# A change to a kernel

A Trainium2 kernel in raw Bass. Each change is traced through the code before it is run; then its result is given, and at the end why.

## The inputs

From the reference program:

~~~python
D_MODEL = 1024
BATCH = 1
SEQ = 256
DEPTH = 2
N_A = DEPTH // 2
N_B = DEPTH - N_A
N_DENSE = (DEPTH + 1) // 2
N_MOE = DEPTH // 2
GLA_HEADS = 4
GLA_DK = D_MODEL // 2 // GLA_HEADS
GLA_DV = D_MODEL // GLA_HEADS
GLA_QK = GLA_HEADS * GLA_DK
GLA_V = GLA_HEADS * GLA_DV
GLA_GATE_RANK = 16
GLA_GATE_NORM = 16.0
GLA_CHUNK = 64
GLA_IN = 2 * GLA_QK + GLA_V + GLA_GATE_RANK + GLA_V
SB_HEADS = 8
SB_HEAD_DIM = D_MODEL // SB_HEADS
SB_BLOCK = 128
FFN_DIM = 2816
N_EXPERTS = 8
TOP_K = 2
EXPERT_DIM = 3584
RMS_EPS = 1e-6
CTX_LEN = 256
GRID_W = 64
N_EVEN = (DEPTH + 1) // 2
N_ODD = DEPTH // 2
A_GROUPS = 4
A_GROUP_DIM = 128
A_WIDTH = A_GROUPS * A_GROUP_DIM
A_CHUNK = 128
B_HEADS = 4
B_HEAD_DIM = 128
B_WIDTH = B_HEADS * B_HEAD_DIM
B_CONV = 3
GDN_CHUNK = 64
AB_SPLITS = (A_WIDTH, 2 * A_WIDTH, 2 * A_WIDTH + 3 * B_WIDTH, 2 * A_WIDTH + 4 * B_WIDTH,
             2 * A_WIDTH + 4 * B_WIDTH + 2 * B_HEADS)
AB_IN = 2 * A_WIDTH + 4 * B_WIDTH + 4 * B_HEADS
C_HEADS = 8
def setup_inputs(seed=0):
    out = dict(first_inputs(seed))
    for name, value in second_inputs(seed + 1).items():
        if name != "x":
            out[name + "_2"] = value
    return out
def setup_inputs(seed=0):
    import zlib
    import numpy as np
    out = dict(_drawn_inputs(seed))
    spreads = {}
    factors = {'ada_b_2': 2.747,
     'norm1_g_2': 4.412,
     'norm2_g_2': 3.21,
     'a_ln_g_2': 8.0,
     'a_ln_b_2': 24.552,
     'b_norm_g_2': 8.0,
     'mla_q_norm_g_2': 8.0,
     'mla_kv_norm_g_2': 8.0,
     'final_g_2': 8.034}
    for name, (base, spread) in spreads.items():
        noise = np.random.default_rng([zlib.crc32(name.encode()), seed]).standard_normal(out[name].shape)
        drawn = base * np.exp(spread * noise) if base else spread * noise
        out[name] = __import__('jax').numpy.asarray(drawn.astype(out[name].dtype))
    for name, factor in factors.items():
        out[name] = (out[name] * factor).astype(out[name].dtype)
    return out
~~~

## The kernel

This version passes the check below. Parts that the changes do not touch are left out, as marked.

~~~python
from contextlib import ExitStack
import numpy as np
import concourse.bass as bass
from concourse import mybir
F32 = mybir.dt.float32
U32 = mybir.dt.uint32
ALU = mybir.AluOpType
ACT = mybir.ActivationFunctionType
AXX = mybir.AxisListType.X
P = 128
D = 1024
KT = D // P
SEQ = 256
TT = SEQ // P
TILE = 2048
RING = 7
# ... lines 17 to 19 left out
EXPERTS = 8
F_MOE = 3584 // P
TILES = 547
# ... lines 23 to 29 stand in the diff
BANKS_CONV = [0, 1, 2, 0, 1, 2, 1]
def since(pattern, s):
    n = len(pattern)
    return next(d for d in range(1, n + 1) if pattern[(s - d) % n] == pattern[s])
class Done:
    def __init__(self, sem, chain):
        self.sem, self.n, self.chain = sem, 0, chain
# ... lines 37 to 41 left out
def build(nc, stream, params, where, out):
    order = []
    n_tiles = stream.shape[0]
    width = params.shape[1]
    with ExitStack() as ctx:
# ... lines 47 to 50 left out
        ring = sb("ring", [P, RING, TILE])
        par = sb("par", [P, width])
        h = sb("h", [P, TT, D])
        cx = sb("cx", [P, TT, D])
        hT = sb("hT", [P, KT, 2 * SEQ])
        ARENA = 19968
        arena = sb("arena", [P, ARENA])
        ada = sb("ada", [P, 2, 48, 2])
        small = sb("small", [P, 512])
        ps = ctx.enter_context(nc.psum_tensor("ps", [P, 8, 512], F32))
# ... lines 61 to 66 left out
        tile_used = Done(sem("tile_used"), chain)
        pe_done = Done(sem("pe_done"), chain)
        act_done = Done(sem("act_done"), chain)
        dve_done = Done(sem("dve_done"), chain)
        pool_done = Done(sem("pool_done"), chain)
# ... lines 72 to 86 left out
        def link(eng, done, ins):
            eng.wait_ge(done.sem, done.by(ins))
        def c(name, a=0, b=None):
            off, n = where[name]
            return par[:, off + a:off + (n if b is None else b)]
        cur = [0]
        def reset(at=0):
            cur[0] = at
# ... lines 95 to 104 left out
        ident, ones = c("ident"), c("ones")
        block = ctx.enter_context(nc.Block())
# ... lines 107 to 115 left out
        def load_turns(sp, first, end):
            with sp.Fori(first, end) as turn:
                for s in range(RING):
                    sp.wait_ge(tile_used.sem, turn * RING + (s - RING + 1))
                    sp.dma_start(ring[:, s, :], stream[turn * RING + s]).then_inc(landed[s], 16)
        def weights(pe, kind=None):
# ... lines 122 to 132 left out
        def feature_tile(banks, src, tok0, ntok, kind=None):
# ... lines 134 to 147 left out
        def token_rows(banks, src, tok0, ktiles, cols=512, kper=4, kind=None):
# ... lines 149 to 160 left out
            return tile_used.n
        def inverse_root(pool, out_, in_):
            link(pool, pool_done, nc.gpsimd.tensor_tensor(out_, in_, half_pow[:, 0:in_.shape[1]], ALU.pow))
# ... lines 164 to 195 stand in the diff
                        pe.wait_ge(dve_done.sem, dve_done.n)
                        for j in range(4):
                            last = nc.tensor.transpose(ps[:, b, j * P:j * P + P],
# ... lines 199 to 205 stand in the diff
                        for dst, gain, shift in outs:
                            for j in range(4):
# ... lines 208 to 218 left out
        def copy_bank(b, dst, cols=slice(0, 512)):
            @block.vector
            def _(dve):
                dve.wait_ge(tile_used.sem, tile_used.n)
                dve.wait_ge(pe_done.sem, pe_done.n) if pe_done.n else None
                dve_done.by(nc.vector.tensor_copy(dst, ps[:, b, cols]))
                freed[b] = [(dve_done, dve_done.n)]
        def add_rows(banks, x, half, gate=None, scratch=None):
            @block.vector
            def _(dve):
                dve.wait_ge(tile_used.sem, tile_used.n)
                for n, b in enumerate(banks):
                    xs = x(n)[:, half * 512:half * 512 + 512]
# ... lines 232 to 238 left out
        def settle():
            @block.tensor
            def _(pe):
                after_all(pe)
        half_pow = small[:, 496:512]
        @block.scalar
        def _(act):
            for t in range(TT):
                act.dma_start(h[:, t, :], out["x"][t * P:t * P + P, :]).then_inc(x_in, 16)
        @block.gpsimd
        def _(pool):
            pool_done.by(nc.gpsimd.memset(half_pow, -0.5))
        for eng in (block.tensor, block.scalar, block.vector, block.gpsimd):
            @eng
            def _(e):
                e.wait_ge(params_in, 16)
                e.wait_ge(x_in, 16 * TT)
        @block.scalar
        def _(act):
            link(act, act_done, nc.scalar.activation(c("cond"), c("cond"), ACT.Silu))
# ... lines 259 to 280 left out
                def _(dve):
                    after_all(dve)
                    dve_done.by(nc.vector.tensor_copy(arow[:, n % 2, :], ps[0:2, 7, :]))
                yield
            @block.tensor
            def _(pe):
                after_all(pe)
                spread(pe, 23)
            @block.vector
            def _(dve):
                after_all(dve)
                dve_done.by(nc.vector.tensor_tensor(ada.rearrange("p l n c -> p (l n c)"), ps[:, 6, 0:192],
                                                    c("ada_b"), ALU.add))
# ... lines 294 to 296 left out
            def _(dve):
                after_all(dve)
                link(dve, dve_done, nc.vector.tensor_scalar(small[:, a:b_], small[:, a:b_], 1.0 / n, EPS,
                                                            ALU.mult, ALU.add))
            @block.gpsimd
            def _(pool):
                after_all(pool)
                inverse_root(pool, small[:, a + 16:b_ + 16], small[:, a:b_])
# ... lines 305 to 353 left out
            def _(dve):
                after_all(dve)
                dve_done.by(nc.vector.tensor_copy(glr[0:16, :], ps[0:16, 0, 0:SEQ]))
# ... lines 357 to 375 left out
            def _(dve):
                after_all(dve)
                dve_done.by(nc.vector.scalar_tensor_tensor(la, ps[:, 1:3, :], 0.0, tmp, ALU.min, ALU.subtract))
# ... lines 379 to 407 left out
            def _(act):
                after_all(act)
                link(act, act_done, nc.scalar.activation(expe, expe, ACT.Exp))
                link(act, act_done, nc.scalar.activation(de, bend, ACT.Exp))
            for n in range(2):
                feature_tile([2 + n, 2 + n], hT, 0, SEQ, "gla")
# ... lines 414 to 421 left out
                feature_tile([4 + n, 4 + n], hT, 0, SEQ, "gla")
# ... lines 423 to 438 left out
                feature_tile([b, b], hT, 0, SEQ, "gla")
# ... lines 440 to 526 left out
            def _(e):
                e.wait_ge(rest_in, 16 * (1 + TT))
# ... lines 529 to 578 left out
        def _(dve):
            dve_done.by(nc.vector.memset(small[:, 480:496], 0.0))
            dve.sem_inc(ffn_act, RING)
        reset()
        xs = take(TT, D)
        norm_T(h, [(hT, c("ffn0"), None)], 0, xs)
        reset()
        hid = take(F_FFN, SEQ)
        sg = take(RING, SEQ)
# ... lines 588 to 593 left out
        xs = take(TT, D)
# ... lines 595 to 597 left out
        xs = take(TT, D)
# ... lines 599 to 651 left out
            def _(dve):
                after_all(dve)
                dve_done.by(nc.vector.tensor_tensor(uu, uu, ps[:, b1, :], ALU.add))
            yield
            @block.scalar
            def _(act):
                after_all(act)
                act_done.by(nc.scalar.activation(uu, uu, ACT.Exp))
            yield
            @block.vector
            def _(dve):
                after_all(dve)
                dve_done.by(nc.vector.tensor_tensor(zs, uu, c("sb_mask"), ALU.mult))
# ... lines 665 to 674 left out
            def _(dve):
                after_all(dve)
                dve_done.by(nc.vector.tensor_copy(hT[:, hh, 0:SEQ], ps[:, b0, 0:SEQ]))
# ... lines 678 to 681 left out
        side_by_side([stick_lane(n) for n in range(SB_LANES)])
# ... lines 683 to 688 left out
        moe_silu = sem("moe_silu")
        moe_hid = sem("moe_hid")
        moe_y = sem("moe_y")
        moe_spread = sem("moe_spread")
        moe_place = sem("moe_place")
# ... lines 694 to 702 stand in the diff
        y = take(D)
        tmp = take(P)
        mark = cur[0]
# ... lines 706 to 713 left out
        gates = take(TT, EXPERTS)
# ... lines 715 to 737 left out
        def _(act):
            after_all(act)
            act_done.by(nc.scalar.activation(wsel[:, :, 1], wsel[:, :, 0], ACT.Exp))
# ... lines 741 to 779 left out
        flag_known = dve_done.n
# ... lines 781 to 786 stand in the diff
                                     start=True, stop=False, skip_group_check=True)
            for e in range(EXPERTS):
                for t in range(TT):
                    last = nc.tensor.transpose(ps[:, 4 + e // 2, (e % 2) * SEQ + t * P:(e % 2) * SEQ + t * P + P],
                                               pick[:, t, e, :], ident)
            pe_done.by(last)
# ... lines 793 to 816 stand in the diff
        turns_per = per // RING
        BODY = 2 * RING
        assert per % RING == 0 and nf % BODY == 0
        moe_t0 = tile_used.n
        slot = lambda k: (moe_t0 + k) % RING
        wait_of = lambda k: 16 * ((moe_t0 + k) // RING + 1)
# ... lines 823 to 836 stand in the diff
        def _(pe):
            after_all(pe)
            gather(pe, 0)
            with pe.Fori(0, EXPERTS) as e:
                with pe.Fori(0, nf // BODY) as g:
                    pe.wait_ge(moe_tokens, e + 1)
                    for s in range(BODY):
                        pe.wait_ge(landed[slot(s)], e * (16 * turns_per) + g * (16 * BODY // RING) + wait_of(s))
                        w = ring[:, slot(s), :].rearrange("p (k n) -> p k n", k=KT)
# ... lines 846 to 852 stand in the diff
                pe.wait_ge(moe_hid, e * nf + (nf + 2))
                gather(pe, e + 1)
                for half in range(2):
                    for d in range(kd):
                        k0 = nf + half * kd + d
# ... lines 858 to 864 stand in the diff
                pe.wait_ge(moe_y, e * 2 + 2)
# ... lines 866 to 873 stand in the diff
        def _(act):
            after_all(act)
            with act.Fori(0, EXPERTS) as e:
                with act.Fori(0, nf // BODY) as g:
# ... lines 878 to 887 stand in the diff
            after_all(dve)
            dve.sem_inc(moe_hid, 2)
            dve.wait_ge(moe_gathered, 1)
            copy_tokens(dve)
            with dve.Fori(0, EXPERTS) as e:
                with dve.Fori(0, nf // BODY) as g:
# ... lines 894 to 900 stand in the diff
        def _(pool):
            after_all(pool)
            pool.sem_inc(moe_spread, 1)
            with pool.Fori(0, EXPERTS) as e:
# ... lines 905 to 909 left out
        def _(dve):
            dve.wait_ge(moe_spread, EXPERTS + 1)
            for t in range(TT):
                ins = nc.vector.tensor_copy(h[:, t, :], ps[:, 2 * t:2 * t + 2, :].rearrange("p b n -> p (b n)"))
            dve.wait_ge(moe_tokens, EXPERTS + 1)
# ... lines 915 to 934 left out
        def _(sp):
            load_turns(sp, 1, moe_turn)
            with sp.If(flag_set(sp)):
# ... lines 938 to 940 left out
                with sp.Fori(0, EXPERTS * per // 2) as i:
                    for s in range(2):
                        sp.wait_ge(over_used, i * 2 + (s + 1))
                        sp.dma_start(oring[:, s, :], stream[i * 2 + (moe_t0 + s)]).then_inc(over_landed[s], 16)
# ... lines 945 to 1007 left out
        def _(dve):
            dve_done.by(nc.vector.tensor_copy(small[:, 480:481], small[:, 481:482]))
# ... lines 1010 to 1025 left out
        def modulation(layer, which, gain, streams=2):
            out_ = []
            @block.vector
            def _(dve):
                after_all(dve)
                for s in range(2):
                    shift = ada[:, layer, 24 * which:24 * which + 8, s]
                    scale = ada[:, layer, 24 * which + 8:24 * which + 16, s]
                    dst = mod[:, s, :]
# ... lines 1035 to 1038 left out
        def gate_rows(layer, which, dst, diag, streams=(0, 1)):
# ... lines 1040 to 1049 left out
                def _(pe):
                    after_all(pe)
                    pe_done.by(nc.tensor.matmul(ps[:, n, :], ones, diag[:, n, :, :].rearrange("p a b -> p (a b)"),
                                                start=True, stop=True))
            for n, (s, q) in enumerate(groups):
                @block.scalar
# ... lines 1056 to 1066 stand in the diff
        vn = take(T4, 512)
        qT, kT = take(GH, 512), take(GH, 512)
        kt, vt = take(T4, GH * P), take(T4, GH * P)
        gT = take(GH, 512)
        settle()
        for n in range(2):
            feature_tile([2 * n, 2 * n + 1], hT, 0, 512)
            for i in range(2):
                @block.scalar
                def _(act):
                    act.wait_ge(tile_used.sem, tile_used.n)
# ... lines 1078 to 1080 left out
        for t in range(T4):
            @block.scalar
            def _(act):
                act.wait_ge(tile_used.sem, tile_used.n)
                act_done.by(nc.scalar.activation(vn[:, t, :], ps[:, 4 + t, :], ACT.Gelu,
                                                 accum_out=small[:, 8 + t:9 + t]))
# ... lines 1087 to 1123 left out
            def _(dve):
                for t in range(T4):
                    last = nc.vector.tensor_tensor(vn[:, t, :], vn[:, t, :], c("ln_b"), ALU.add)
                dve_done.by(last)
# ... lines 1128 to 1131 left out
                def _(pe):
                    after_all(pe)
                feature_tile([6, 7], hT, 0, 512)
                @block.scalar
                def _(act):
                    after_all(act)
                    for i in range(2):
                        act_done.by(nc.scalar.activation(gT[:, 2 * n + i, :], ps[:, 6 + i, :], ACT.Silu))
# ... lines 1140 to 1151 left out
            def _(dve):
                after_all(dve)
                link(dve, dve_done, nc.vector.tensor_copy(abv.rearrange("p t n -> p (t n)"), ps[:, 6, 0:64]))
                dve_done.by(nc.vector.tensor_tensor(lal, abv[:, :, 0:8], bc8(c("dt_bias")), ALU.add))
# ... lines 1156 to 1182 left out
                def _(pe):
                    after_all(pe)
# ... lines 1185 to 1286 left out
        PAIR = 2
# ... lines 1288 to 1290 left out
        both = lambda m: m.unsqueeze(1).to_broadcast([P, PAIR, P])
# ... lines 1292 to 1309 left out
        def _(dve):
            after_all(dve)
            nc.vector.memset(osum, 0.0)
            dve_done.by(nc.vector.tensor_copy(gcs.rearrange("p t n -> p (t n)"), ps[:, 0, 0:32]))
        @block.scalar
        def _(act):
            after_all(act)
            act_done.by(nc.scalar.activation(bgs, gcs, ACT.Exp))
        @block.vector
        def _(dve):
            after_all(dve)
            dve_done.by(nc.vector.tensor_tensor(bgs, bgs, beta, ALU.mult))
# ... lines 1322 to 1333 left out
            def _(dve):
                after_all(dve)
                dve_done.by(nc.vector.memset(S, 0.0))
# ... lines 1337 to 1412 left out
                    def _(act):
                        after_all(act)
                        act_done.by(nc.scalar.activation(lab, ps[:, ba, lo], ACT.Copy))
# ... lines 1416 to 1464 left out
                def _(act):
                    after_all(act)
                    act_done.by(nc.scalar.activation(vnew, ps[:, bb, lo], ACT.Copy))
# ... lines 1468 to 1487 left out
        side_by_side([delta_pair(d, pair) for d in range(2) for pair in range(2)])
# ... lines 1489 to 1498 left out
        def _(dve):
            after_all(dve)
            link(dve, dve_done, nc.vector.tensor_scalar(small[:, 24:40], small[:, 8:24], 1.0 / P, EPS,
                                                        ALU.mult, ALU.add))
        @block.gpsimd
        def _(pool):
            after_all(pool)
            inverse_root(pool, small[:, 8:24], small[:, 24:40])
# ... lines 1507 to 1513 left out
        for hh in range(GH):
# ... lines 1515 to 1521 left out
            def _(dve):
                after_all(dve)
                dve_done.by(nc.vector.scalar_tensor_tensor(yT[:, 4 + hh, :], ps[:, hh, :], c("b_norm"),
                                                           gT[:, hh, :], ALU.mult, ALU.mult))
# ... lines 1526 to 1545 left out
        def _(dve):
            dve.sem_inc(conv_side, 2 * RING)
            dve.sem_inc(conv_hid, RING)
        def conv_feed_forward(layer, ntok):
# ... lines 1550 to 1560 left out
            def _(pe):
                after_all(pe)
                def up(g, s):
# ... lines 1564 to 1571 left out
                    last.then_inc(tile_used.sem, 1)
                turns(pe, nf, looped, up)
            @block.scalar
            def _(act):
                after_all(act)
                def gate(g, s):
                    b = BANKS_CONV[s]
                    act.wait_ge(tile_used.sem, g * RING + (t0 + s + 1))
# ... lines 1580 to 1584 left out
                    nc.scalar.activation(cg[:, b, :], cg[:, b, :], ACT.Silu).then_inc(conv_silu, 1)
# ... lines 1586 to 1613 left out
        def second_ffn(layer, both):
            nonlocal hT
            reset()
# ... lines 1617 to 1633 stand in the diff
        kr2 = take(T4, P)
# ... lines 1635 to 1660 stand in the diff
            x1, x2 = src[:, :, 0:32], src[:, :, 32:64]
            nc.vector.tensor_tensor(a_, x1, cos, ALU.mult)
            link(dve, dve_done, nc.vector.tensor_tensor(b_, x2, sin, ALU.mult))
            link(dve, dve_done, nc.vector.tensor_tensor(dst[:, :, 0:32], a_, b_, ALU.subtract))
# ... lines 1665 to 1775 stand in the diff
            b0, b1 = 2 * lane, 2 * lane + 1
            st = small[:, 64 + 8 * lane:72 + 8 * lane]
            for hh in range(lane, MH, MLA_LANES):
                ro = 64 * (hh % 2)
                for t in range(TT):
# ... lines 1781 to 1787 stand in the diff
                    yield
# ... lines 1789 to 1795 left out
                    def _(act):
                        after_all(act)
                        act_done.by(nc.scalar.activation(pp, ps[:, b0, :], ACT.Exp, bias=st[:, 1:2], scale=scale,
                                                         accum_out=st[:, 2:3]))
# ... lines 1800 to 1828 left out
                def _(dve):
                    after_all(dve)
                    dve_done.by(nc.vector.tensor_copy(oT[:, hh, :], ps[:, b0, 0:SEQ]))
                yield
        side_by_side([latent_lane(n) for n in range(MLA_LANES)])
        @block.vector
        def _(dve):
            after_all(dve)
            dve_done.by(nc.vector.tensor_copy(hT[:, :, 0:SEQ], oT))
# ... lines 1838 to 1840 left out
            def _(e):
                after_all(e)
# ... lines 1843 to 1847 left out
        def _(sp):
            load_turns(sp, moe_turn, n_tiles // RING)
            for t in range(n_tiles // RING * RING, n_tiles):
                sp.wait_ge(tile_used.sem, t - RING + 1)
                sp.dma_start(ring[:, t % RING, :], stream[t]).then_inc(landed[t % RING], 16)
# ... lines 1853 to 1857 left out
def weight_stream(i, order):
    tiles = []
# ... lines 1860 to 1863 left out
    def rows(w, col, cols=512, kper=4):
# ... lines 1865 to 1867 left out
        for k0 in range(0, k, kper):
            t = np.zeros((kper, P, wide), np.float32)
            part = wk[k0:k0 + kper]
# ... lines 1871 to 1880 left out
    of_ada, tiles[:] = list(tiles), []
    w = i["gla_w_in"][0]
    span(w, 0, 1024)
# ... lines 1884 to 1891 stand in the diff
    for f in range(F_FFN):
# ... lines 1893 to 1910 left out
    def conv_ffn(layer):
        for f in range(F_FFN):
            features(i["ffn_w_up_2"][layer], f * P, FF + f * P)
# ... lines 1914 to 1928 stand in the diff
def parameters(i):
# ... lines 1930 to 1981 left out
        before = (j < k) if d == 0 else (j > k)
# ... lines 1983 to 1996 left out
    where, at = {"first": sum(out[name].shape[1] for name in early)}, 0
# ... lines 1998 to 2000 left out
    return np.concatenate(list(out.values()), axis=1).astype(f32), where
def kernel(**inputs):
# ... lines 2003 to 2013 left out
    aps = {n: nc.dram_tensor(n, a, F32, kind="ExternalInput").ap() for n, a in shapes.items()}
    out = nc.dram_tensor("out_0", (SEQ, D), F32, kind="ExternalOutput").ap()
    order = build(nc, aps["in_stream"], aps["in_params"], where,
                  {"x": aps["in_x"], "ctx": aps["in_ctx"], "out": out})
# ... lines 2018 to 2020 left out
~~~

## The check

Each version is built for the chip and then run in the instruction-level simulator with its race detector on. The run must end, and the outputs must be finite and agree with the reference within bounds. A version can fail by a data race, a semaphore race, a deadlock, NaN or inf, wrong values, a read of memory that it has not written, or a refusal by the build. The simulator fills memory that was never written with NaN and refuses most reads of bytes that still belong to an earlier tile. The race detector takes semaphore waits and drains, with what follows from them, as order. Queue order serves between TensorE's matmuls and transposes, except in the row-tile case below; on another engine it does not order a compute instruction's write after an earlier compute instruction's read, whatever the distance. It also counts as data races, when nothing orders them, two engines on one PSUM bank and 32-partition quadrant, reads included; two matmuls from different row tiles of one tiling mode into one bank and quadrant; and two Pool instructions in which different Q7 cores both read or both write the same 16 partitions, the cores being counted from each operand's start partition. A wait on an engine's compute instruction covers its earlier compute instructions. Most reads of SBUF or PSUM bytes last written under another tensor's name are refused, padding included.

## Change 1, to the kernel above

~~~diff
--- before.py
+++ after.py
@@ -23,7 +23,7 @@
 F_FFN = 2816 // P
 FF = 2816
 EPS = 1e-6
-CAP = P
+CAP = 96
 GH = 4
 MH = 8
 BANKS_PLAIN = [0, 1, 2, 3, 0, 1, 2]
@@ -164,32 +164,32 @@
         def norm_T(*args):
             for _ in norm_T_steps(*args):
                 pass
-        def norm_T_steps(x, outs, tok0, scratch):
+        def norm_T_steps(x, outs, tok0, scratch, bank0=0, at=0):
             for t in range(TT):
                 @block.scalar
                 def _(act):
                     after_all(act)
                     link(act, act_done, nc.scalar.activation(scratch[:, t, :], x[:, t, :], ACT.Square,
-                                                             accum_out=small[:, t:t + 1]))
+                                                             accum_out=small[:, at + t:at + t + 1]))
             yield
             @block.vector
             def _(dve):
                 dve.wait_ge(act_done.sem, act_done.n)
-                link(dve, dve_done, nc.vector.tensor_scalar(small[:, 2:4], small[:, 0:2], 1.0 / D, EPS,
+                link(dve, dve_done, nc.vector.tensor_scalar(small[:, at + 2:at + 4], small[:, at:at + 2], 1.0 / D, EPS,
                                                             ALU.mult, ALU.add))
             @block.gpsimd
             def _(pool):
                 pool.wait_ge(dve_done.sem, dve_done.n)
-                inverse_root(pool, small[:, 4:6], small[:, 2:4])
+                inverse_root(pool, small[:, at + 4:at + 6], small[:, at + 2:at + 4])
             yield
             for t in range(TT):
                 @block.vector
                 def _(dve):
                     dve.wait_ge(pool_done.sem, pool_done.n)
                     link(dve, dve_done, nc.vector.tensor_scalar(scratch[:, t, :], x[:, t, :],
-                                                                small[:, 4 + t:5 + t], None, ALU.mult))
+                                                                small[:, at + 4 + t:at + 5 + t], None, ALU.mult))
                 for q in range(2):
-                    b = (2 * t + q) % 4
+                    b = bank0 + (2 * t + q) % 4
                     @block.tensor
                     def _(pe):
                         claim(pe, b)
@@ -199,7 +199,7 @@
                                                        scratch[:, t, (4 * q + j) * P:(4 * q + j + 1) * P], ident)
                         pe_done.by(last)
                 for q in range(2):
-                    b = (2 * t + q) % 4
+                    b = bank0 + (2 * t + q) % 4
                     @block.vector
                     def _(dve):
                         dve.wait_ge(pe_done.sem, pe_done.n - 1 + q)
@@ -694,9 +694,9 @@
         reset()
         xn = take(TT, D)
         norm_T(h, [(hT, c("ffn1"), None)], 0, xn)
-        hid = take(F_MOE, P)
-        sg = take(2, P)
-        hTe = take(KT, P)
+        hid = take(F_MOE, CAP)
+        sg = take(2, CAP)
+        hTe = take(KT, CAP)
         pick = take(TT, EXPERTS + 1, P)
         place = take(EXPERTS, SEQ)
         placed = take(SEQ)
@@ -781,6 +781,19 @@
         @block.tensor
         def _(pe):
             after_all(pe)
+            for e in range(EXPERTS):
+                for t in range(TT):
+                    last = nc.tensor.matmul(ps[:, 4, e:e + 1], pick[:, t, e, :], gates[:, t, e:e + 1],
+                                            start=(t == 0), stop=(t == TT - 1))
+            pe_done.by(last)
+        slot_gate = small[:, 280:280 + EXPERTS]
+        @block.vector
+        def _(dve):
+            after_all(dve)
+            dve_done.by(nc.vector.tensor_copy(slot_gate, ps[:, 4, 0:EXPERTS]))
+        @block.tensor
+        def _(pe):
+            after_all(pe)
             for t in range(TT):
                 for half in range(2):
                     nc.tensor.matmul(ps[:, 2 * t + half, :], ident, h[:, t, half * 512:half * 512 + 512],
@@ -793,24 +806,8 @@
         @block.vector
         def _(dve):
             after_all(dve)
-            dve_done.by(nc.vector.tensor_copy(place.rearrange("p e t -> p (e t)"),
-                                              ps[:, 4:8, :].rearrange("p b n -> p (b n)")))
-        for e in range(EXPERTS):
-            @block.vector
-            def _(dve):
-                after_all(dve)
-                nc.vector.tensor_copy(sg[:, 0, :], gates[:, 0, e:e + 1].to_broadcast([P, P]))
-                dve_done.by(nc.vector.tensor_copy(sg[:, 1, :], gates[:, 1, e:e + 1].to_broadcast([P, P])))
-            @block.tensor
-            def _(pe):
-                after_all(pe)
-                for t in range(TT):
-                    last = nc.tensor.matmul(ps[:, 4, t * P:t * P + P], sg[:, t, :], ident, start=True, stop=True)
-                pe_done.by(last)
-            @block.vector
-            def _(dve):
-                after_all(dve)
-                dve_done.by(nc.vector.tensor_tensor(place[:, e, :], place[:, e, :], ps[:, 4, 0:SEQ], ALU.mult))
+            dve_done.by(nc.vector.tensor_tensor(place, ps[:, 4:8, :].rearrange("p b (e t) -> p (b e) t", e=2),
+                                                slot_gate.unsqueeze(2).to_broadcast([P, EXPERTS, SEQ]), ALU.mult))
         nf = F_MOE
         kd = nf // 4
         per = nf + 2 * kd
@@ -823,14 +820,14 @@
         def gather(pe, e):
             for k in range(KT):
                 for t in range(TT):
-                    last = nc.tensor.matmul(ps[:, 4 + k // 4, (k % 4) * P:(k % 4) * P + P],
+                    last = nc.tensor.matmul(ps[:, 4 + k // 4, (k % 4) * P:(k % 4) * P + CAP],
                                             xn[:, t, k * P:k * P + P],
-                                            pick[:, t, bass.ds(e, 1), :].rearrange("p a n -> p (a n)"),
+                                            pick[:, t, bass.ds(e, 1), 0:CAP].rearrange("p a n -> p (a n)"),
                                             start=(t == 0), stop=(t == TT - 1), skip_group_check=True)
             last.then_inc(moe_gathered, 1)
         def copy_tokens(dve):
             for k in range(KT):
-                last = nc.vector.tensor_scalar(hTe[:, k, :], ps[:, 4 + k // 4, (k % 4) * P:(k % 4) * P + P],
+                last = nc.vector.tensor_scalar(hTe[:, k, :], ps[:, 4 + k // 4, (k % 4) * P:(k % 4) * P + CAP],
                                                c("ffn1")[:, k:k + 1], None, ALU.mult)
             last.then_inc(moe_tokens, 1)
         @block.tensor
@@ -846,7 +843,7 @@
                         pe.wait_ge(moe_hid, e * nf + g * BODY + (s + 1))
                         for half in range(2):
                             for k in range(KT):
-                                last = nc.tensor.matmul(ps[:, 4 + s % 2, half * P:half * P + P],
+                                last = nc.tensor.matmul(ps[:, 4 + s % 2, half * P:half * P + CAP],
                                                         w[:, k, half * P:half * P + P], hTe[:, k, :],
                                                         start=(k == 0), stop=(k == KT - 1), skip_group_check=True)
                         last.then_inc(tile_used.sem, 1)
@@ -858,7 +855,7 @@
                         pe.wait_ge(landed[slot(k0)], e * (16 * turns_per) + wait_of(k0))
                         w = ring[:, slot(k0), :].rearrange("p (k n) -> p k n", k=4)
                         for j in range(4):
-                            last = nc.tensor.matmul(ps[:, 6 + half, :], hid[:, 4 * d + j, :], w[:, j, :],
+                            last = nc.tensor.matmul(ps[0:CAP, 6 + half, :], hid[:, 4 * d + j, :], w[:, j, :],
                                                     start=(d == j == 0), stop=(d == kd - 1 and j == 3),
                                                     skip_group_check=True)
                         last.then_inc(tile_used.sem, 1)
@@ -866,8 +863,8 @@
                 pe.wait_ge(moe_place, e + 1)
                 for half in range(2):
                     for t in range(TT):
-                        last = nc.tensor.matmul(ps[:, 2 * t + half, :], placed[:, t * P:t * P + P],
-                                                y[:, half * 512:half * 512 + 512], start=False, stop=False,
+                        last = nc.tensor.matmul(ps[:, 2 * t + half, :], placed[0:CAP, t * P:t * P + P],
+                                                y[0:CAP, half * 512:half * 512 + 512], start=False, stop=False,
                                                 skip_group_check=True)
                 last.then_inc(moe_spread, 1)
         @block.scalar
@@ -878,10 +875,10 @@
                     for s in range(BODY):
                         act.wait_ge(tile_used.sem, e * per + g * BODY + (moe_t0 + s + 1))
                         act.wait_ge(moe_hid, e * nf + g * BODY + (s + 1))
-                        nc.scalar.activation(sg[:, s % 2, :], ps[:, 4 + s % 2, 0:P], ACT.Silu).then_inc(moe_silu, 1)
+                        nc.scalar.activation(sg[:, s % 2, :], ps[:, 4 + s % 2, 0:CAP], ACT.Silu).then_inc(moe_silu, 1)
                 for half in range(2):
                     act.wait_ge(tile_used.sem, e * per + (moe_t0 + nf + (half + 1) * kd))
-                    nc.scalar.activation(y[:, half * 512:half * 512 + 512], ps[:, 6 + half, :],
+                    nc.scalar.activation(y[0:CAP, half * 512:half * 512 + 512], ps[0:CAP, 6 + half, :],
                                          ACT.Copy).then_inc(moe_y, 1)
         @block.vector
         def _(dve):
@@ -894,7 +891,7 @@
                     for s in range(BODY):
                         dve.wait_ge(moe_silu, e * nf + g * BODY + (s + 1))
                         nc.vector.tensor_tensor(hid[:, g * BODY + s, :], sg[:, s % 2, :],
-                                                ps[:, 4 + s % 2, P:2 * P], ALU.mult).then_inc(moe_hid, 1)
+                                                ps[:, 4 + s % 2, P:P + CAP], ALU.mult).then_inc(moe_hid, 1)
                 dve.wait_ge(moe_gathered, e + 2)
                 copy_tokens(dve)
         @block.gpsimd
@@ -1056,11 +1053,12 @@
                 def _(act):
                     after_all(act) if n == 0 else None
                     act_done.by(nc.scalar.activation(dst[:, s, q * 512:q * 512 + 512], ps[:, n, :], ACT.Copy))
-        reset()
-        xs = take(TT, D)
+        def norm_both(context, latent):
+            reset()
+            side_by_side([norm_T_steps(cx, [(hT, *context)], 0, take(TT, D)),
+                          norm_T_steps(h, [(hT, *latent)], SEQ, take(TT, D), 4, 440)])
         (sc_l, sh_l), (sc_c, sh_c) = modulation(0, 0, c("norm1_0"))
-        norm_T(cx, [(hT, sc_c, sh_c)], 0, xs)
-        norm_T(h, [(hT, sc_l, sh_l)], SEQ, xs)
+        norm_both((sc_c, sh_c), (sc_l, sh_l))
         reset()
         T4 = 4
         uT = take(4, 512)
@@ -1617,17 +1615,15 @@
             xs = take(TT, D)
             (sc_l, sh_l), (sc_c, sh_c) = modulation(layer, 1, c(f"norm2_{layer}"))
             if both:
-                norm_T(cx, [(hT, sc_c, sh_c)], 0, xs)
-            norm_T(h, [(hT, sc_l, sh_l)], SEQ if both else 0, xs)
+                norm_both((sc_c, sh_c), (sc_l, sh_l))
+            else:
+                norm_T(h, [(hT, sc_l, sh_l)], 0, xs)
             reset()
             hid = conv_feed_forward(layer, 512 if both else 256)
             gated_out(layer, 1, hid, 4 if both else 2, F_FFN)
         second_ffn(0, True)
-        reset()
-        xs = take(TT, D)
         (sc_l, sh_l), (sc_c, sh_c) = modulation(1, 0, c("norm1_1"))
-        norm_T(cx, [(hT, sc_c, sh_c)], 0, xs)
-        norm_T(h, [(hT, sc_l, sh_l)], SEQ, xs)
+        norm_both((sc_c, sh_c), (sc_l, sh_l))
         reset()
         zkv = take(T4, 320)
         zq = take(TT, 384)
@@ -1635,26 +1631,16 @@
         ckvT = take(2, 512)
         krT = take(512)
         cqT = take(3, SEQ)
-        settle()
-        token_rows([0, 1, 2, 3], hT, 0, KT, cols=320)
-        for t in range(T4):
-            copy_bank(t, zkv[:, t, :], slice(0, 320))
-        token_rows([4, 5], hT, SEQ, KT, cols=384)
-        for t in range(TT):
-            copy_bank(4 + t, zq[:, t, :], slice(0, 384))
-        mark = cur[0]
-        sq = take(384)
-        @block.scalar
-        def _(act):
-            after_all(act)
-            for t in range(T4):
-                link(act, act_done, nc.scalar.activation(sq[:, 0:256], zkv[:, t, 0:256], ACT.Square,
-                                                         accum_out=small[:, 8 + t:9 + t]))
-            for t in range(TT):
-                link(act, act_done, nc.scalar.activation(sq, zq[:, t, :], ACT.Square,
-                                                         accum_out=small[:, 12 + t:13 + t]))
-        rstd_of((8, 12), 256)
-        rstd_of((12, 14), 384)
+        qnT = take(MH, SEQ)
+        qr = take(TT, 512)
+        qrT = take(4, SEQ)
+        ra, rb = take(8, 32), take(8, 32)
+        v = take(T4, D)
+        MLA_LANES = 4
+        lane_pp = [take(512) for _ in range(MLA_LANES)]
+        lane_pT = [take(T4, SEQ) for _ in range(MLA_LANES)]
+        knT = [hT[:, n, :] for n in range(MH)]
+        oT = qnT
         def rotate(dve, dst, src, t, n, a_, b_):
             cos = c("cos", 32 * t, 32 * t + 32).unsqueeze(1).to_broadcast([P, n, 32])
             sin = c("sin", 32 * t, 32 * t + 32).unsqueeze(1).to_broadcast([P, n, 32])
@@ -1665,111 +1651,174 @@
             nc.vector.tensor_tensor(a_, x2, cos, ALU.mult)
             link(dve, dve_done, nc.vector.tensor_tensor(b_, x1, sin, ALU.mult))
             link(dve, dve_done, nc.vector.tensor_tensor(dst[:, :, 32:64], a_, b_, ALU.add))
-        ra, rb = take(8, 32), take(8, 32)
-        @block.vector
-        def _(dve):
-            after_all(dve)
-            for t in range(T4):
-                link(dve, dve_done, nc.vector.tensor_scalar(zkv[:, t, 0:256], zkv[:, t, 0:256],
-                                                            small[:, 24 + t:25 + t], None, ALU.mult))
-                kr = zkv[:, t, 256:320].unsqueeze(1)
-                if t < 2:
-                    link(dve, dve_done, nc.vector.tensor_copy(kr2[:, t, 0:64], zkv[:, t, 256:320]))
-                else:
-                    rotate(dve, kr2[:, t, 0:64].unsqueeze(1), kr, t - 2, 1, ra[:, 0:1, :], rb[:, 0:1, :])
-                link(dve, dve_done, nc.vector.tensor_copy(kr2[:, t, 64:128], kr2[:, t, 0:64]))
-            for t in range(TT):
-                link(dve, dve_done, nc.vector.tensor_scalar(zq[:, t, :], zq[:, t, :],
-                                                            small[:, 28 + t:29 + t], None, ALU.mult))
-        @block.tensor
-        def _(pe):
-            after_all(pe)
-            for t in range(T4):
+        def key_lane():
+            sq = lane_pp[0]
+            ka, kb = (lane_pp[2][:, a:a + 32].unsqueeze(1) for a in (0, 32))
+            @block.tensor
+            def _(pe):
+                after_all(pe)
+            token_rows([0, 1, 2, 3], hT, 0, KT, cols=320, kind="keys")
+            @block.vector
+            def _(dve):
+                after_all(dve)
+                for t in range(T4):
+                    dve_done.by(nc.vector.tensor_copy(zkv[:, t, :], ps[:, t, 0:320]))
+            @block.scalar
+            def _(act):
+                after_all(act)
+                for t in range(T4):
+                    link(act, act_done, nc.scalar.activation(sq[:, 0:256], ps[:, t, 0:256], ACT.Square,
+                                                             accum_out=small[:, 8 + t:9 + t]))
+            yield
+            rstd_of((8, 12), 256)
+            yield
+            @block.vector
+            def _(dve):
+                after_all(dve)
+                for t in range(T4):
+                    nc.vector.tensor_scalar(zkv[:, t, 0:256], zkv[:, t, 0:256], small[:, 24 + t:25 + t], None,
+                                            ALU.mult)
+                nc.vector.tensor_copy(kr2[:, 0:2, 0:64], zkv[:, 0:2, 256:320])
+                for t in range(2, T4):
+                    rotate(dve, kr2[:, t, 0:64].unsqueeze(1), zkv[:, t, 256:320].unsqueeze(1), t - 2, 1, ka, kb)
+                dve_done.by(nc.vector.tensor_copy(kr2[:, :, 64:128], kr2[:, :, 0:64]))
+            yield
+            @block.tensor
+            def _(pe):
+                after_all(pe)
+                for t in range(T4):
+                    for k in range(2):
+                        nc.tensor.transpose(ps[:, k, t * P:t * P + P], zkv[:, t, k * P:k * P + P], ident)
+                    last = nc.tensor.transpose(ps[:, 2, t * P:t * P + P], kr2[:, t, :], ident)
+                pe_done.by(last)
+            yield
+            @block.vector
+            def _(dve):
+                after_all(dve)
                 for k in range(2):
-                    nc.tensor.transpose(ps[:, k, t * P:t * P + P], zkv[:, t, k * P:k * P + P], ident)
-                last = nc.tensor.transpose(ps[:, 2, t * P:t * P + P], kr2[:, t, :], ident)
-            for t in range(TT):
+                    nc.vector.tensor_scalar(ckvT[:, k, :], ps[:, k, :], c("kv_n")[:, k:k + 1], None, ALU.mult)
+                dve_done.by(nc.vector.tensor_copy(krT, ps[:, 2, :]))
+            yield
+            for what in range(2):
+                for part in range(2):
+                    @block.tensor
+                    def _(pe):
+                        after_all(pe)
+                        if part == 0:
+                            state["w"] = weights(pe, "keys").rearrange("p (k n) -> p k n", k=2)
+                        w = state["w"]
+                        for b in range(4):
+                            i = 4 * part + b
+                            for k in range(2):
+                                if what == 0:
+                                    lhs, rhs = w[:, k, i * P:i * P + P], ckvT[:, k, :]
+                                else:
+                                    t, n = i // 2, i % 2
+                                    lhs, rhs = ckvT[:, k, t * P:t * P + P], w[:, k, n * 512:n * 512 + 512]
+                                last = nc.tensor.matmul(ps[:, b, :], lhs, rhs, start=(k == 0), stop=(k == 1))
+                        (tile_used if part == 1 else pe_done).by(last)
+                    def copy(eng_copy, done, banks):
+                        for b in banks:
+                            i = 4 * part + b
+                            dst = knT[i] if what == 0 else v[:, i // 2, (i % 2) * 512:(i % 2) * 512 + 512]
+                            done.by(eng_copy(dst, ps[:, b, :]))
+                    @block.vector
+                    def _(dve):
+                        after_all(dve)
+                        copy(nc.vector.tensor_copy, dve_done, (0, 1))
+                    @block.scalar
+                    def _(act):
+                        after_all(act)
+                        copy(lambda o, x: nc.scalar.activation(o, x, ACT.Copy), act_done, (2, 3))
+                    yield
+        def query_lane():
+            sq = lane_pp[1]
+            @block.tensor
+            def _(pe):
+                after_all(pe)
+            token_rows([4, 5], hT, SEQ, KT, cols=384, kind="queries")
+            @block.vector
+            def _(dve):
+                after_all(dve)
+                for t in range(TT):
+                    dve_done.by(nc.vector.tensor_copy(zq[:, t, :], ps[:, 4 + t, 0:384]))
+            @block.scalar
+            def _(act):
+                after_all(act)
+                for t in range(TT):
+                    link(act, act_done, nc.scalar.activation(sq[:, 0:384], ps[:, 4 + t, 0:384], ACT.Square,
+                                                             accum_out=small[:, 12 + t:13 + t]))
+            yield
+            rstd_of((12, 14), 384)
+            yield
+            @block.vector
+            def _(dve):
+                after_all(dve)
+                for t in range(TT):
+                    last = nc.vector.tensor_scalar(zq[:, t, :], zq[:, t, :], small[:, 28 + t:29 + t], None, ALU.mult)
+                dve_done.by(last)
+            yield
+            @block.tensor
+            def _(pe):
+                after_all(pe)
+                for t in range(TT):
+                    for k in range(3):
+                        last = nc.tensor.transpose(ps[:, 4 + k, t * P:t * P + P], zq[:, t, k * P:k * P + P], ident)
+                pe_done.by(last)
+            yield
+            @block.vector
+            def _(dve):
+                after_all(dve)
                 for k in range(3):
-                    last = nc.tensor.transpose(ps[:, 3 + k, t * P:t * P + P], zq[:, t, k * P:k * P + P], ident)
-            pe_done.by(last)
-        @block.vector
-        def _(dve):
-            after_all(dve)
-            for k in range(2):
-                nc.vector.tensor_scalar(ckvT[:, k, :], ps[:, k, :], c("kv_n")[:, k:k + 1], None, ALU.mult)
-            nc.vector.tensor_copy(krT, ps[:, 2, :])
-            for k in range(3):
-                last = nc.vector.tensor_scalar(cqT[:, k, :], ps[:, 3 + k, 0:SEQ], c("q_n")[:, k:k + 1], None,
-                                               ALU.mult)
-            dve_done.by(last)
-        reset(mark)
-        qnT = take(MH, SEQ)
-        qr = take(TT, 512)
-        qrT = take(4, SEQ)
-        ra, rb = take(8, 32), take(8, 32)
-        knT = hT.rearrange("p k t -> p (k t)").rearrange("p (h t) -> p h t", h=MH)
-        v = take(T4, D)
-        MLA_LANES = 4
-        lane_pp = [take(512) for _ in range(MLA_LANES)]
-        lane_pT = [take(T4, SEQ) for _ in range(MLA_LANES)]
-        oT = qnT
-        settle()
-        for n in range(2):
-            @block.tensor
-            def _(pe):
-                w = weights(pe).rearrange("p (k n) -> p k n", k=4)
-                claim(pe, 6, 7)
-                for i in range(4):
-                    for k in range(3):
-                        last = nc.tensor.matmul(ps[:, 6 + i // 2, (i % 2) * SEQ:(i % 2) * SEQ + SEQ],
-                                                w[:, k, i * P:i * P + P], cqT[:, k, :],
-                                                start=(k == 0), stop=(k == 2))
-                tile_used.by(last)
-            for i in range(2):
-                copy_bank(6 + i, qnT[:, 4 * n + 2 * i:4 * n + 2 * i + 2, :].rearrange("p h t -> p (h t)"))
-        token_rows([0, 1], cqT, 0, 3)
-        @block.vector
-        def _(dve):
-            after_all(dve)
-            for t in range(TT):
-                rotate(dve, qr[:, t, :].rearrange("p (h n) -> p h n", h=8),
-                       ps[:, t, :].rearrange("p (h n) -> p h n", h=8), t, 8, ra, rb)
-        @block.tensor
-        def _(pe):
-            after_all(pe)
-            for k in range(4):
+                    last = nc.vector.tensor_scalar(cqT[:, k, :], ps[:, 4 + k, 0:SEQ], c("q_n")[:, k:k + 1], None,
+                                                   ALU.mult)
+                dve_done.by(last)
+            yield
+            @block.tensor
+            def _(pe):
+                after_all(pe)
+            token_rows([4, 5], cqT, 0, 3, kind="queries")
+            yield
+            @block.vector
+            def _(dve):
+                after_all(dve)
                 for t in range(TT):
-                    last = nc.tensor.transpose(ps[:, 2 + k // 2, (k % 2) * SEQ + t * P:(k % 2) * SEQ + t * P + P],
-                                               qr[:, t, k * P:k * P + P], ident)
-            pe_done.by(last)
-        @block.vector
-        def _(dve):
-            after_all(dve)
-            dve_done.by(nc.vector.tensor_copy(qrT.rearrange("p k t -> p (k t)"), ps[:, 2:4, :]))
-        settle()
-        @block.tensor
-        def _(pe):
-            w = weights(pe).rearrange("p (k n) -> p k n", k=2)
-            for i in range(MH):
-                for k in range(2):
-                    last = nc.tensor.matmul(ps[:, i, :], w[:, k, i * P:i * P + P], ckvT[:, k, :],
-                                            start=(k == 0), stop=(k == 1))
-            tile_used.by(last)
-        for i in range(MH):
-            copy_bank(i, knT[:, i, :])
-        @block.tensor
-        def _(pe):
-            w = weights(pe).rearrange("p (k n) -> p k n", k=2)
-            claim(pe, *range(8))
-            for t in range(T4):
-                for n in range(2):
-                    for k in range(2):
-                        last = nc.tensor.matmul(ps[:, 2 * t + n, :], ckvT[:, k, t * P:t * P + P],
-                                                w[:, k, n * 512:n * 512 + 512], start=(k == 0), stop=(k == 1))
-            tile_used.by(last)
-        for t in range(T4):
+                    rotate(dve, qr[:, t, :].rearrange("p (h n) -> p h n", h=8),
+                           ps[:, 4 + t, :].rearrange("p (h n) -> p h n", h=8), t, 8, ra, rb)
             for n in range(2):
-                copy_bank(2 * t + n, v[:, t, n * 512:n * 512 + 512])
+                @block.tensor
+                def _(pe):
+                    if n:
+                        after_all(pe)
+                    w = weights(pe, "queries").rearrange("p (k n) -> p k n", k=4)
+                    for i in range(4):
+                        for k in range(3):
+                            last = nc.tensor.matmul(ps[:, 6 + i // 2, (i % 2) * SEQ:(i % 2) * SEQ + SEQ],
+                                                    w[:, k, i * P:i * P + P], cqT[:, k, :],
+                                                    start=(k == 0), stop=(k == 2))
+                    tile_used.by(last)
+                @block.scalar
+                def _(act):
+                    after_all(act)
+                    act_done.by(nc.scalar.activation(qnT[:, 4 * n:4 * n + 4, :].rearrange("p h t -> p (h t)"),
+                                                     ps[:, 6:8, :].rearrange("p b n -> p (b n)"), ACT.Copy))
+                yield
+            @block.tensor
+            def _(pe):
+                after_all(pe)
+                for k in range(4):
+                    for t in range(TT):
+                        last = nc.tensor.transpose(ps[:, 4 + k // 2, (k % 2) * SEQ + t * P:(k % 2) * SEQ + t * P + P],
+                                                   qr[:, t, k * P:k * P + P], ident)
+                pe_done.by(last)
+            yield
+            @block.vector
+            def _(dve):
+                after_all(dve)
+                dve_done.by(nc.vector.tensor_copy(qrT.rearrange("p k t -> p (k t)"), ps[:, 4:6, :]))
+            yield
+        state = {}
+        side_by_side([key_lane(), query_lane()])
         scale = float(128 + 64) ** -0.5
         def latent_lane(lane):
             pp, pT = lane_pp[lane], lane_pT[lane]
@@ -1781,7 +1830,7 @@
                     @block.tensor
                     def _(pe):
                         after_all(pe)
-                        nc.tensor.matmul(ps[:, b0, :], qnT[:, hh, t * P:t * P + P], knT[:, hh, :],
+                        nc.tensor.matmul(ps[:, b0, :], qnT[:, hh, t * P:t * P + P], knT[hh],
                                          start=True, stop=False)
                         pe_done.by(nc.tensor.matmul(ps[:, b0, :], qrT[ro:ro + 64, hh // 2, t * P:t * P + P],
                                                     krT[ro:ro + 64, :], start=False, stop=True))
@@ -1884,8 +1933,10 @@
     rows(w, 1024), rows(w, 1536)
     span(w, 2064, 3088)
     of_gla, tiles[:] = list(tiles), []
-    turn = {"ada": iter(of_ada), "gla": iter(of_gla)}
-    tiles.extend(next(turn[kind]) for kind in order)
+    def in_turn(**lists):
+        turn = {kind: iter(tiles_) for kind, tiles_ in lists.items()}
+        return [next(turn[kind]) for kind in order if kind in turn]
+    tiles.extend(in_turn(ada=of_ada, gla=of_gla))
     both_halves(i["gla_w_out"][0])
     g, u = i["ffn_w_gate"][0], i["ffn_w_up"][0]
     gu = np.concatenate([g, u], axis=1)
@@ -1914,15 +1965,19 @@
         both_halves(i["ffn_w_down_2"][layer])
     conv_ffn(0)
     w = i["mla_w_in_2"][0]
+    before, tiles[:] = list(tiles), []
     rows(w, 384, 320)
+    ukv = i["mla_w_ukv_2"][0].reshape(256, MH, 256)
+    rows(ukv[:, :, 0:128].reshape(256, D), 0, D, 2)
+    rows(ukv[:, :, 128:256].reshape(256, D), 0, D, 2)
+    keys, tiles[:] = list(tiles), []
     rows(w, 0, 384)
     uq = i["mla_w_uq_2"][0].reshape(384, MH, 192)
     nope = uq[:, :, 0:128].reshape(384, MH * 128)
+    rows(uq[:, :, 128:192].reshape(384, MH * 64), 0)
     rows(nope, 0), rows(nope, 512)
-    rows(uq[:, :, 128:192].reshape(384, MH * 64), 0)
-    ukv = i["mla_w_ukv_2"][0].reshape(256, MH, 256)
-    rows(ukv[:, :, 0:128].reshape(256, D), 0, D, 2)
-    rows(ukv[:, :, 128:256].reshape(256, D), 0, D, 2)
+    queries, tiles[:] = list(tiles), before
+    tiles.extend(in_turn(keys=keys, queries=queries))
     both_halves(i["mla_w_out_2"][0])
     conv_ffn(1)
     return np.stack(tiles)
~~~

### Trace

1. Hunks in order.
 - `CAP` goes from 128 to 96.
 - `norm_T_steps` gains `bank0` and `at`, which move its PSUM banks and its `small` columns.
 - `hid`, `sg`, `hTe` shrink to CAP columns.
 - `place` is scaled by `slot_gate` (`small[:, 280:288]`, through bank 4) in place of the per-expert loop over `sg`.
 - `gather`, `copy_tokens`, the expert matmuls, `y` and `placed` are cut to 96 columns or partitions.
 - `norm_both` runs two norms side by side, on banks 0-3 with `small` 0 and banks 4-7 with `small` 440.
 - The latent attention front becomes `key_lane` (banks 0-3) and `query_lane` (banks 4-7); `knT` becomes a list of `hT` slices.
 - `weight_stream` orders the "keys" and "queries" tiles by `order`.

2. Slot gates. For each e, two matmuls write `ps[:, 4, e:e+1]`, t=0 with start and t=1 with stop. Does the start for e=1 spoil e=0? The Trainium skill says that a first matmul clears written bits over the bank but leaves the data, and group 0 is finished by then, so column 0 keeps its sum. DVE copies bank 4 after `after_all(dve)`. PE transposes into bank 4 only after its own `after_all(pe)`. The multiply has one PSUM input; `p b (e t) -> p (b e) t` has strides 512 and 256 with e=2, so it merges into 8 rows of 256. One slot holds one token at most, so a per-slot gate equals the old per-token gate. An empty slot has a zero `pick` column. Whether `small` 280-287 is free is decided in lines left out.

3. Experts at 96. `gather` writes `(k%4)*128` to `+96`; `copy_tokens` reads exactly that, into `hTe[:, k, :]` of 96. The up matmuls write columns 0-95 and 128-223; ACT reads `0:CAP` and DVE reads `P:P + CAP`. The down product writes `ps[0:96, 6+half]`; ACT fills `y[0:96]`; the spread reads `placed[0:96]` and `y[0:96]`, both from partition 0. No partition of `y` above 95 is read here. The semaphore counts per expert (nf for `moe_hid`, 2 for `moe_y`) are unchanged. `pick[..., 0:CAP]` with a size-1 axis is merged by `p a n -> p (a n)`; a size-1 axis adds no step, though the builder's treatment is not printed. Overflow beyond 96 goes to the flag branch, whose body is left out.

4. `norm_both`. Lane 0 uses `small` 0-5 and banks 0-3; lane 1 uses `small` 440-445 and banks 4-7. Can PE write bank 4 while an older reader is active? The chain is ACT `after_all`, then DVE on `act_done.n`, Pool on `dve_done.n`, DVE on `pool_done.n`, PE on `dve_done.n`. Every earlier access is therefore ordered before the transposes. The wait `pe_done.n - 1 + q` stays within one lane's t trip, as the printed part of that loop shows no yield. The scratches are two separate takes, and the `hT` halves are columns 0-255 and 256-511. Both Pool powers start at partition 0, so each core meets its own partitions. Where `mod` lives is not printed.

5. Arena of the latent part, in elements: 1280 + 768 + 512 + 1024 + 512 + 768 = 4864; with `qnT` 2048, `qr` 1024, `qrT` 1024, `ra`/`rb` 512, `v` 4096, `lane_pp` 2048 and `lane_pT` 4096 it is 19712, or 78848 bytes. `ARENA` 19968 is 79872 bytes. It fits with 1024 bytes spare.

6. `knT` over `hT`. Could the key lane overwrite `hT` before the query lane reads it? The query's `token_rows([4, 5], hT, ...)` is emitted in its first step. The `knT` copies come in the key's sixth and seventh steps, behind `after_all` on DVE and ACT, so this is ordered. `rstd_of((8, 12))` gives columns 24-27 and `rstd_of((12, 14))` gives 28-29, which match their reads.

7. Banks of the query lane. Transposes use 4, 5, 6; the second `token_rows` uses 4 and 5 after `after_all(pe)`. The n=0 matmuls write 6 and 7 without a new wait. Bank 6 was last read by the `cqT` scaling, and the PE's earlier `after_all` already covers that. The rotation reads 4 and 5 only.

8. Tile lists. Keys: two tiles for 320 columns, then one for k and one for v. Queries: two tiles, the rope tile, two nope tiles. The calls ask for 2+1+1 and 2+1+2, with rope before nope. The lists match the calls within each kind.

9. Ring release. The loader does `sp.wait_ge(tile_used.sem, turn * RING + (s - RING + 1))` before overwriting the slot. Tile T+7 therefore goes into T's slot once the count is T+1: the count is taken to mean that tiles 0 to T are finished. Does each tile get counted before a later tile is? In `key_lane`, part 0 takes `state["w"] = weights(pe, "keys")...` and ends with `(tile_used if part == 1 else pe_done).by(last)`. Part 0 does not count its tile. A `yield` follows, and part 1 reads `state["w"]` again.

10. Trace the steps, `side_by_side` being left out but taking turns as its name and `order` imply. The key's steps 1-5 are rows, rstd, scale, transpose, copy; 6 and 7 are k parts 0 and 1; 8 and 9 are v parts 0 and 1. The query's steps 1-5 are rows, rstd, scale, transpose, copy; 6 is the rope `token_rows`, 7 is nope n=0, 8 is nope n=1.
 - Let the count be T before key step 6. Key step 6 holds tile T, and the count stays T.
 - Query step 6 runs its matmuls and raises `tile_used` (that `token_rows` counts is seen in `return tile_used.n`); the count becomes T+1.
 - SP's wait for tile T+7 now holds, and its DMA writes slot T % 7.
 - Key step 7 then reads `state["w"]`, the same slot, for heads 4-7.

11. Does anything order that DMA after key step 7? Its only printed wait is on `tile_used`, satisfied by query step 6. PE's `after_all` in step 7 waits for earlier compute, and nothing shown makes it wait for a load into a slot already in use. Tile T+7 exists, since the output weights and all of `conv_ffn(1)` follow in the stream. If `weights` picks its slot from `tile_used.n`, query step 6 also gets slot T and wrong weights; if it keeps its own counter, the slot is right. Under both, the overwrite of slot T is unordered with step 7's reads. The pattern recurs with v: key step 8 holds a tile while query step 8 counts another. A shift of one step between the lanes would still leave one held tile beside a counting step.

12. Weighing. The expert cut, the slot gates and the paired norms close on the printed lines, apart from the left-out parts named. The ring fault needs no particular timing: a DMA write and TensorE reads of one ring slot have no semaphore between them, and the detector works by order. Wrong values would be a consequence of the same fault and would be met later. The forecast is a data race on `ring` in the latent attention front.

Verdict before the run: it fails with a data race (chance of passing: 9 in 100).

### Result

The version failed with a data race.

~~~text
RaceCondition: Single-core race (core 0)
WRITE(ring) without proper synchronization with prior op READ(ring) which is PE instruction #7714, but this WRITE is only synchronized with PE instructions through #7713. The current op is SDMA packets on HWDGE queue of SP (qSPDynamicHW) engines 0,1,2,3,4,5,6,7,8,9,10,11,12,13,14,15 (#515 on engine 0).
Prior Instruction I-14414 :  PE Matmult wait:S[pool_done]>=16 out=[dt.float32@ps_set:[[4096, 128], [1, 512]]] in=[dt.float32@arena_set+2560:[[19968, 128], [1, 512]], dt.float32@ring_set+512:[[14336, 128], [1, 128]]] start_tensor_calc=True stop_tensor_calc=False tile_size=(128, 128) tile_position=(0, 0) 
Current Instruction I-16758 :  SP DMACopy out=[dt.float32@ring_set:[[14336, 128], [1, 2048]], R64[SP_bcreg0_lo:SP_bcreg0_hi]] in=[dt.float32@in_stream_set:R[SP_tmp_16756][[2048, 128], [1, 2048]], R64[SP_bcreg0_lo:SP_bcreg0_hi]] queue=qSPDynamicHW mode=Copy oob_is_err=True cce_op=AluOpType.bypass single_packet=False ant_dge_precooked=True  update:S[landed0]+=16
~~~

## Trying a fix

Steps 9 to 11 found it: PE #7714 reads `ring_set+512` against `arena_set+2560`, which is head 4, k=0, the first matmul of part 1 on `ckvT`. The SP write to slot 0 (`landed0`) is ordered only through #7713. Part 0's tile must be counted before `query_lane` counts another.

~~~diff
--- before.py
+++ after.py
@@ -1731,5 +1731,5 @@
                         after_all(act)
                         copy(lambda o, x: nc.scalar.activation(o, x, ACT.Copy), act_done, (2, 3))
-                    yield
+                yield
         def query_lane():
             sq = lane_pp[1]
~~~

With the `yield` after both parts, each key tile is taken, read eight heads long and counted before `query_lane` takes one, so the count again covers only finished tiles. Both parts keep banks 0-3 and their `after_all` waits, and the order of tile requests stays keys, then queries. No space or count changes. The query lane finishes alone. What remains is a fault later in the attention that the race hid, or something in left-out lines; a pass is likely. Chance of passing: 86 in 100.

The patched version passed the check.

The pass confirms that the race is gone and that no second fault hid behind it; the patched version was not run on a chip. The patch cures the fault; no step of the query lane falls between the two parts any more. Two forecast claims are loose: "eight heads long" fits the k tile, not v, and the order overall changes, since v now comes before nope n=0, which `in_turn` follows.

## Why change 1 failed

SP's only wait before a refill is on `tile_used`, so the count has to mean that every tile below it is finished, whichever lane raised it. Before the change each of the k and v products was one PE block over all eight banks that took its tile and ended with `tile_used.by(last)`, so no tile was held while another was counted.

A chip could be harmed too: by the Trainium skill, DMA engines wait on no semaphores; the wait is on the issuing sequencer, and here it is already met. Not run on a chip.

The trace in hindsight. Steps 9 to 11 decided it, and they hold. Step 10 rested on `side_by_side` taking turns, whose lines are left out; the message fits that.

Step 11 left open how `weights` picks its slot, and the runs do not settle it; in the patched version a held tile is counted before the next is taken, so either way of picking works. The recurrence with v was not reached, and the patched version removes it with the same line. The patched version keeps `CAP = 96` and passes, so the cut of step 3 holds for the check's inputs; whether its left-out overflow branch was taken is not shown.

To carry over. When lanes that share a counted ring are interleaved, check at each `yield` between a lane's taking of a tile and its increment of the release count whether another lane can count a later tile there. If it can, that increment can free the slot that is still held.
